# A change to a kernel

A Trainium2 kernel in raw Bass. Each change is traced through the code before it is run; then its result is given, and at the end why.

## The inputs

From the reference program:

~~~python
D_MODEL = 1024
BATCH = 1
SEQ = 256
DEPTH = 2
N_EVEN = (DEPTH + 1) // 2
N_ODD = DEPTH // 2
N_VRES = max(N_EVEN - 1, 0)
MIX_HALF = D_MODEL // 2
RW_WIDTH = MIX_HALF
RW_HEAD_DIM = 64
RW_HEADS = RW_WIDTH // RW_HEAD_DIM
RW_DECAY_RANK = 64
RW_ICLR_RANK = 64
RW_GATE_RANK = 128
RW_VRES_RANK = 32
RW_SHIFT_COLS = 3 * RW_WIDTH + RW_DECAY_RANK + RW_ICLR_RANK + RW_GATE_RANK
RW_SPLITS = (RW_WIDTH, 2 * RW_WIDTH, 3 * RW_WIDTH, 3 * RW_WIDTH + RW_DECAY_RANK,
             3 * RW_WIDTH + RW_DECAY_RANK + RW_ICLR_RANK)
RW_LN_EPS = 64e-5
POOL_WIDTH = MIX_HALF
POOL_WINDOWS = (2, 4, 8, 16)
POOL_GROUPS = len(POOL_WINDOWS)
POOL_GROUP_DIM = POOL_WIDTH // POOL_GROUPS
EVEN_IN = RW_SHIFT_COLS + POOL_WIDTH
EVEN_MIX = RW_WIDTH + POOL_WIDTH
DA_WIDTH = MIX_HALF
DA_HEAD_DIM = 64
DA_VALUE_DIM = 2 * DA_HEAD_DIM
DA_HEADS = DA_WIDTH // DA_VALUE_DIM
DA_QK_COLS = DA_HEADS * 2 * DA_HEAD_DIM
ROPE_THETA = 10000.0
Q_BLOCK = 128
SUBLN_EPS = 1e-5
S5_WIDTH = MIX_HALF
def setup_inputs(seed=0):
    out = dict(first_inputs(seed))
    for name, value in second_inputs(seed + 1).items():
        if name != "x":
            out[name + "_2"] = value
    return out
def setup_inputs(seed=0):
    import zlib
    import numpy as np
    out = dict(_drawn_inputs(seed))
    spreads = {}
    factors = {'rw_a0': 2.94,
     'rw_ln_g': 3.434,
     'rw_ln_b': 2.908,
     'da_q_norm': 4.146,
     'da_k_norm': 6.255,
     'da_lam_q1': 3.899,
     'da_lam_k1': 5.083,
     'da_subln': 4.423,
     's5_a_re': 64.0,
     's5_a_im': 24.928,
     's5_log_step': 23.016,
     's5_b_re': 25.064,
     's5_b_im': 30.112,
     's5_c_re': 25.528,
     's5_c_im': 28.512,
     'moe_b_group': 3.385,
     'moe_b_expert': 3.596,
     'conv_b_2': 3.132,
     'd_skip_2': 6.34,
     'ssd_norm_w_2': 4.168,
     'norm_ffn_w_2': 2.98,
     'final_norm_w_2': 8.259}
    for name, (base, spread) in spreads.items():
        noise = np.random.default_rng([zlib.crc32(name.encode()), seed]).standard_normal(out[name].shape)
        drawn = base * np.exp(spread * noise) if base else spread * noise
        out[name] = jnp.asarray(drawn.astype(out[name].dtype))
    for name, factor in factors.items():
        out[name] = (out[name] * factor).astype(out[name].dtype)
    return out
~~~

## The kernel

This version passes the check below. Parts that the changes do not touch are left out, as marked.

~~~python
import math
from contextlib import ExitStack, contextmanager
import numpy as np
import concourse.bass as bass
from concourse import mybir
from concourse.alu_op_type import AluOpType as ALU
F32 = mybir.dt.float32
F32R = mybir.dt.float32r
ACT = mybir.ActivationFunctionType
AX = mybir.AxisListType
MUL, ADD, SUB, MAX, MIN = ALU.mult, ALU.add, ALU.subtract, ALU.max, ALU.min
T = 256
# ... lines 13 to 30 left out
    at, out = 0, {}
# ... lines 32 to 111 left out
        self.ps, self.order = ps, list(order)
# ... lines 113 to 144 left out
def half2(p):
    return p.rearrange("p (a b) -> p a b", a=2)
class Kernel:
    def __init__(self, nc, ctx, Wd, Pd, x_in, out_d, stages):
        self.stages, self.Wd, self.Pd, self.x_in, self.out_d = stages, Wd, Pd, x_in, out_d
        def sb(name, n, t=F32):
            return ctx.enter_context(nc.sbuf_tensor(name, [128, n], t))
        def sem(name):
            return ctx.enter_context(nc.semaphore(name))
# ... lines 154 to 171 left out
        self.ps = ctx.enter_context(nc.psum_tensor("ps", [128, 8, 512], F32))
        self.banks, self.low, self.high = (Banks(self.ps, range(*r)) for r in ((0, 8), (0, 4), (4, 8)))
# ... lines 174 to 177 left out
        self.at = {}
# ... lines 179 to 181 left out
        self.offs, at = [], 0
        for _, k, n in self.chunks:
# ... lines 184 to 226 left out
    def aside(self, sem):
# ... lines 228 to 231 left out
        for st, before in (("moe0", "even"), ("moe1", "odd")):
            if st in self.stages:
                done = before in self.stages or None
                for name, at, when in areas[st]:
                    out[f"{st}_{name}"] = (self.AR[:, at:at + SLOT], sem(f"s_{st}_{name}"), done and when)
                r, when = (self.CS_T[:, 1440:1728], None) if st == "moe0" else (self.CS_T[:, 0:288], done and "odd roped1")
                if st == "moe1":
                    at = norm_bufs(self, st).end + MOE_SMALL
                    out[st + "_u0_0"] = ((self.AR[:, at:at + 3072], self.CS_T[:, 288:1312]), sem(f"s_{st}_u0_0"),
# ... lines 241 to 243 left out
    def restart(self):
        for s in self.sig.values():
            s.total, s.n = s.n, 0
        for banks in (self.banks, self.low, self.high):
            banks.clear()
        self.cut = {"a": 0, "v": 0}
    def keep(self, name, of):
        b = of.of[name]
        self.banks.of[name] = b
        for banks in (self.banks, self.low, self.high):
            if b in banks.order:
                banks.held[b] = name
    def after(self, name):
        if self.counting:
            return self.s_in, 1
        return self.at[name]
# ... lines 260 to 269 left out
        _, k, m = self.chunks[i]
# ... lines 271 to 276 left out
        at = PT[name][0]
# ... lines 278 to 285 left out
class Area:
    def __init__(self, of, at=0, end=NA):
        self.of, self.at, self.end = of, at, end
    def __call__(self, *shape, of=None):
        n = int(np.prod(shape))
        a, self.at = self.at, self.at + n
        assert self.at <= self.end, self.at
# ... lines 293 to 302 left out
    before = K.stage_before(st)
# ... lines 304 to 306 left out
def weave(*parts):
    parts = list(parts)
    while parts:
        parts = [g for g in parts if next(g, 1) is None]
def bank(K, pe, name, of=None):
# ... lines 312 to 321 left out
def s5_top():
    return NA - 8192
def s5_bufs(K):
    b, buf = Box(), Area(K.CS_T, 1408, 1946)
# ... lines 326 to 328 left out
    buf = Area(K.AR, s5_top() - 2048)
# ... lines 330 to 354 left out
    S, b = K.sig[st, "dve"], s5_bufs(K)
# ... lines 356 to 358 left out
    def tt(out, x, y, op):
        v.tensor_tensor(out, x, y, op).then_inc(*S.up())
# ... lines 361 to 423 left out
    S, b = K.sig[st, "act"], s5_bufs(K)
# ... lines 425 to 438 left out
def norm_bufs(K, st):
    b, late = Box(), st[:3] in ("hyb", "ffn", "fin")
    area = Area(K.AR, NA - 2056 if late else 2048)
# ... lines 442 to 445 left out
    before = K.stage_before(st)
# ... lines 447 to 449 left out
def squares_act(K, a, st, t, n):
    S, b = K.sig[st, "act"], norm_bufs(K, st)
    half_ready(K, a, st, t, n)
    cs, ss = slice(n * 512, (n + 1) * 512), [b.ss[:, i:i + 1] for i in (2 * t, 2 * t + 1, 4 + t)]
# ... lines 454 to 460 left out
def early_squares_act(K, a, st, c, junk, up, now):
    b, cs = norm_bufs(K, st), slice(512 * (c - 1), 256 * (c + 1))
# ... lines 463 to 470 left out
def last_squares_act(K, a, st, t):
    S, b = K.sig[st, "act"], norm_bufs(K, st)
# ... lines 473 to 475 left out
    part, mean = b.ss[:, 2 * t + 1:2 * t + 2], b.ss[:, 4 + t:5 + t]
    a.activation(b.xn[:, t, 768:1024], K.X[:, t, 768:1024], ACT.Square, accum_out=part).then_inc(*S.up())
    a.wait_ge(*S.now())
    a.activation(mean, part, ACT.Sqrt, bias=mean, scale=1.0 / 1024).then_inc(*S.up(f"{st} root{t}"))
def root_ready_act(K, a, st):
    S = K.sig[st, "act"]
# ... lines 482 to 487 left out
    S, b = K.sig[st, "act"], norm_bufs(K, st)
# ... lines 489 to 510 left out
    S, b = K.sig[st, "dve"], norm_bufs(K, st)
# ... lines 512 to 517 left out
    S, b = K.sig[st, "dve"], norm_bufs(K, st)
# ... lines 519 to 534 left out
def norm_pe(K, pe, st):
    S, b, ident = K.sig[st, "pe"], norm_bufs(K, st), K.par("ident", 0, 128)
    of, p = K.high if K.stage_before(st) == "odd" else K.banks, {}
# ... lines 538 to 556 left out
def norm_T_dve(K, v, st):
    S, g = K.sig[st, "dve"], "g_" + st
    norm_dve(K, v, st)
    params_ready(K, v, st)
    for k in (0, 4):
        p = K.banks[f"{st} nT{k}"]
        v.wait_ge(*K.after(f"{st} nT{k}"))
        v.tensor_scalar(K.HT[:, k, :], p[:, 0:256], K.par(g, k), None, MUL).then_inc(*S.up())
        v.tensor_scalar(K.HT[:, k + 1, :], p[:, 256:512], K.par(g, k + 1), None, MUL).then_inc(
            *S.up(f"{st} nT{k} read"))
def norm_T_act(K, a, st):
    S, g = K.sig[st, "act"], "g_" + st
    norm_act(K, a, st)
    params_ready(K, a, st)
    for k in (2, 6):
        p = K.banks[f"{st} nT{k}"]
        a.wait_ge(*K.after(f"{st} nT{k}"))
        a.activation(K.HT[:, k, :], p[:, 0:256], ACT.Copy, scale=K.par(g, k)).then_inc(*S.up())
        a.activation(K.HT[:, k + 1, :], p[:, 256:512], ACT.Copy, scale=K.par(g, k + 1)).then_inc(
# ... lines 576 to 579 left out
def moe_bufs(K, st):
    b = norm_bufs(K, st)
    buf = Area(K.AR, b.end, NA - 3 * SLOT)
# ... lines 583 to 590 left out
    b.XGs = [K.HT[:, i:i + 4, :].rearrange("p a (b c) -> p (a b) c", b=2) for i in (0, 4)]
    b.SG = [buf(512)]
    assert buf.at <= b.end + MOE_SMALL
    buf.at = b.end + MOE_SMALL
# ... lines 595 to 598 left out
    b.YS = [K.AR[:, i:i + 1024].rearrange("p (a b) -> p a b", a=2) for i in (0, 1024)]
# ... lines 600 to 607 left out
def turn_pe(K, pe, st):
    S, ident = K.sig[st, "pe"], K.par("ident", 0, 128)
    of = K.high if K.stage_before(st) in ("even", "odd") else K.banks
# ... lines 611 to 618 left out
def turned(K, st, t, n):
    return K.HT[:, 4 * n:4 * n + 4, t * 128:(t + 1) * 128], K.banks[f"{st} T{t}{n}"].rearrange("p (k n) -> p k n", k=4)
def turn_dve(K, v, st):
    S = K.sig[st, "dve"]
# ... lines 623 to 625 left out
    for n in range(2):
        dst, src = turned(K, st, 0, n)
# ... lines 628 to 630 left out
def turn_act(K, a, st):
    S = K.sig[st, "act"]
# ... lines 633 to 638 left out
    for n in range(2):
        dst, src = turned(K, st, 1, n)
# ... lines 641 to 643 left out
def moe_pe(K, pe, st):
    S, b, l = K.sig[st, "pe"], moe_bufs(K, st), int(st[-1])
# ... lines 646 to 649 left out
    for t in range(2):
        p = bank(K, pe, f"{st} r{t}")
        for k in range(8):
            if k % 4 == 0:
                pe.wait_ge(*K.after(f"{st} T{t}{k // 4} read"))
            r = pe.matmul(p[:, 0:36], K.HT[:, k, t * 128:(t + 1) * 128], c[:, k, :], start=k == 0, stop=k == 7)
        r.then_inc(*S.up(f"{st} r{t}", f"free {st}_r"))
    p = bank(K, pe, st + " pos")
    for _ in range(3):
# ... lines 659 to 678 left out
    for q in range(NE // 4):
# ... lines 680 to 683 left out
        for part in "gu":
            p = bank(K, pe, f"{st} {part}{q}")
            for c in range(4):
                if part == "g" and (c % 2 == 0 or q == 0):
                    pe.wait_ge(*K.after(f"{st} x{q}{2 * c} read"))
                name = f"{st}_{part}{q}_{c}"
# ... lines 690 to 696 left out
                r.then_inc(*S.up("free " + name, f"{st} {part}{q}"))
                if part == "g" and q == 0 and c < 2:
                    gather(0, 2 * c + 4, 2)
            if part == "g" and q == 0:
# ... lines 701 to 738 left out
    for c in range(4):
        name = f"{st}_d{q}_{c}"
        w, cs = K.chunk(name), slice(c * 256, (c + 1) * 256)
# ... lines 742 to 758 left out
def moe_act(K, a, st):
    S, b, l = K.sig[st, "act"], moe_bufs(K, st), int(st[-1])
# ... lines 761 to 765 left out
    beside = s5_pre_act(K, a, st) if K.stage_after(st) == "odd" else iter(())
    for q in range(NE // 4):
# ... lines 768 to 773 left out
        a.activation(b.SC[u], half2(K.banks[f"{st} sT{q}"][:, 0:256]), ACT.Copy).then_inc(*S.up(f"{st} sT{q} read"))
        next(beside, None)
# ... lines 776 to 779 left out
        next(beside, None)
# ... lines 781 to 788 left out
    next(beside, None)
    over_act(K, a, st, l, flag)
def moe_dve(K, v, st):
    S, b, l = K.sig[st, "dve"], moe_bufs(K, st), int(st[-1])
# ... lines 793 to 865 left out
    v.tensor_tensor(b.POS, half2(pos[:, 0:64]), b.Sf, MUL).then_inc(*S.up(st + " pos read"))
# ... lines 867 to 913 left out
    beside = s5_pre_dve(K, v, st) if K.stage_after(st) == "odd" else iter(())
    for q in range(NE // 4):
# ... lines 916 to 931 left out
        next(beside, None)
# ... lines 933 to 944 left out
        next(beside, None)
# ... lines 946 to 952 left out
    next(beside, None)
    over_dve(K, v, st, l, flag)
def over_bufs(K):
    b, A = Box(), K.AR
# ... lines 957 to 966 left out
def over_path(K, e, st, name, flag, hint=None):
# ... lines 968 to 977 left out
    dve, act, pe, _ = K.over[l]
# ... lines 979 to 981 left out
def over_pe(K, pe, st, l, flag, hint):
    b, (dve, act, done, dma), HT = over_bufs(K), K.over[l], K.HT
    with over_path(K, pe, st, "pe", flag, hint):
        xn = norm_bufs(K, st).xn
        for k in range(8):
            for t in range(2):
                r = pe.transpose(K.ps[:, k // 2, k % 2 * 256 + t * 128:k % 2 * 256 + t * 128 + 128],
# ... lines 989 to 991 left out
        for e in range(NE):
# ... lines 993 to 995 left out
            for i in range(4):
                for k in range(8):
                    pe.matmul(K.ps[:, i, 0:256], b.wg[:, k, i * 128:(i + 1) * 128], HT[:, k, :], start=k == 0, stop=k == 7)
                for k in range(8):
                    r = pe.matmul(K.ps[:, 4 + i, 0:256], b.wu[:, k, i * 128:(i + 1) * 128], HT[:, k, :], start=k == 0,
# ... lines 1001 to 1003 left out
            for t in range(2):
                for n in range(2):
                    for k in range(4):
                        r = pe.matmul(K.ps[:, 2 * t + n, :], b.hi[:, k, t * 128:(t + 1) * 128],
# ... lines 1008 to 1010 left out
def over_act(K, a, st, l, flag):
    b, (dve, done, pe, dma) = over_bufs(K), K.over[l]
    with over_path(K, a, st, "act", flag):
        a.wait_ge(pe, 1)
        for k in range(8):
            a.activation(K.HT[:, k, :], K.ps[:, k // 2, k % 2 * 256:k % 2 * 256 + 256], ACT.Copy,
                         scale=K.par("g_" + st, k)).then_inc(done, 1)
        for e in range(NE):
# ... lines 1019 to 1021 left out
            a.activation(b.sg, K.ps[:, 0:4, 0:256], ACT.Silu).then_inc(done, 1)
        over_end(K, a, l)
        nxt, at = K.stage_after(st), 8 + NE
# ... lines 1025 to 1029 left out
def over_dve(K, v, st, l, flag):
    b, (done, act, pe, dma), G = over_bufs(K), K.over[l], kept_gates(K, l)
    with over_path(K, v, st, "dve", flag):
        for e in range(NE):
            v.wait_ge(act, e + 9)
            v.tensor_tensor(b.hi, K.ps[:, 4:8, 0:256], b.sg, MUL).then_inc(done, 1)
            for t in range(2):
                v.wait_ge(pe, 8 * e + 7 + 2 * t)
                v.scalar_tensor_tensor(out=K.X[:, t, :], in0=K.ps[:, 2 * t:2 * t + 2, :].rearrange("p n d -> p (n d)"),
                                       scalar=G[:, t, e:e + 1], in1=K.X[:, t, :], op0=MUL, op1=ADD).then_inc(done, 1)
        over_end(K, v, l)
def over_sp(K, sp, st, l):
    b, (dve, act, pe, dma) = over_bufs(K), K.over[l]
    with over_path(K, sp, st, "sp", over_flag(K, sp, st, l)):
        for e in range(NE):
            q, j = e // 4, e % 4
            sp.wait_ge(pe, 8 * e + 1)
            for part, dst in ((0, b.wg), (4, b.wu), (8, b.wd)):
                for c in range(4):
                    o = K.offs[K.index[f"{st}_{'gud'[part // 4]}{q}_{c}"]]
                    if part == 8 and q == NE // 4 - 1:
# ... lines 1051 to 1053 left out
                    src = K.Wd[o:o + 128 * SLOT].rearrange("(p k n) -> p k n", p=128, k=8 if part < 8 else 4)
                    if part < 8:
# ... lines 1056 to 1061 left out
def c2(v):
    return v.rearrange("p (c n) -> p c n", c=2)
def even_bufs(K):
    b, cv, buf = Box(), K.consts("even_c"), Area(K.AR)
# ... lines 1066 to 1072 left out
    buf.at = base
# ... lines 1074 to 1083 left out
    buf.at = late
# ... lines 1085 to 1092 left out
    ht, slot = Area(K.HT.rearrange("p k t -> p (k t)")), Area(K.RING, 2 * SLOT + 288, 3 * SLOT)
# ... lines 1094 to 1107 left out
def half_bufs(s, hf):
    h = Box()
    h.cs = slice(2 * hf, 2 * hf + 2)
# ... lines 1111 to 1116 left out
def staggered(parts):
    parts, t = list(parts), 0
    while parts:
        parts = [(at, g) for at, g in parts if t < at or next(g, 1) is None]
# ... lines 1121 to 1138 left out
def even_pe(K, pe, st):
    S, b = K.sig[st, "pe"], even_bufs(K)
# ... lines 1141 to 1144 left out
    def proj(i):
        pe.wait_ge(*K.landed(f"even_in{i}"))
        for j in range(0, 4 if i < 4 else 2, 2):
            for _ in proj_T_pe(K, pe, S, f"even_in{i}", j * 128, K.HT, 8, f"even u{i * 4 + j}", j == 2 or i == 4,
                               first=st if i == 3 and j == 0 else None):
                pass
# ... lines 1151 to 1162 left out
    for j in (0, 2):
        pw, pa, pg = (bank(K, pe, f"even {n}{j}") for n in "wag")
        pe.wait_ge(*K.after("even gate"))
        for i in range(2):
            cs, o = slice((j + i) * 128, (j + i + 1) * 128), slice(i * 256, (i + 1) * 256)
# ... lines 1168 to 1171 left out
        for i in range(2):
            cs, o = slice((j + i) * 128, (j + i + 1) * 128), slice(i * 256, (i + 1) * 256)
# ... lines 1174 to 1186 left out
    def chunks(hp):
        s = b.sets[hp % 2]
        halves = [(half_bufs(s, hf), hf, f"even {hp}{hf} ") for hf in range(2)]
        late = K.high if hp == 3 else K.banks
        yield
        yield
        for h, hf, nm in halves:
            def ar(c):
                return s.AHRH[:, :, (2 * hf + c) * 64:(2 * hf + c + 1) * 64]
            def bi(c):
                at = b.aa_at + hp * 256 + (2 * hf + c) * 64
                d = b.i2_at - at
                return K.AR[:, at:at + 2 * d].rearrange("p (x d) -> p x d", x=2)[:, :, 0:64]
# ... lines 1200 to 1319 left out
        for name, ready, x in ((f"even mean{hp}", f"even y{hp}2 read", b.YT[:, hp, :]),
                               (f"even var{hp}", f"even squares{hp}", b.Y2[hp])):
# ... lines 1322 to 1365 left out
def even_act(K, a, st):
    S, b = K.sig[st, "act"], even_bufs(K)
    begin(K, a, st)
    norm_T_act(K, a, st)
    def proj(i):
        for j in range(0, 4 if i < 4 else 2, 2):
            f = i * 4 + j
            a.wait_ge(*K.after(f"even u{f}"))
            a.activation(b.U[:, f:f + 2, :], half2(K.banks[f"even u{f}"]), ACT.Copy).then_inc(*S.up(f"even u{f} read"))
# ... lines 1375 to 1382 left out
    for j in (0, 2):
        a.wait_ge(*K.after(f"even a{j}"))
        for i in range(2):
            o = slice(i * 256, (i + 1) * 256)
# ... lines 1387 to 1391 left out
        a.activation(b.GG[:, j:j + 2, :], half2(K.banks[f"even g{j}"]), ACT.Copy).then_inc(*S.up(f"even g{j} read"))
# ... lines 1393 to 1403 left out
    def decays(hp):
        s = b.sets[hp % 2]
        a.wait_ge(*K.after(f"even logs{hp}"))
        a.activation(b.LD[:, hp, :], b.LD[:, hp, :], ACT.Exp, scale=-decay).then_inc(*S.up(f"even beside{hp}"))
# ... lines 1408 to 1411 left out
    def chunks(hp):
# ... lines 1413 to 1423 left out
        for h, hf, nm in halves:
            p = K.banks[nm + "B"]
            copy(s.VS[:, h.cs, :], c2(p[:, 256:384]), nm + "D", nm + "VS")
            copy(s.BS[:, h.cs, :], c2(p[:, 384:512]), nm + "D")
# ... lines 1428 to 1434 left out
        for h, hf, nm in halves:
            copy(h.D4, c2(K.banks[nm + "D4"][:, 0:256]), nm + "D4", nm + "D4 read")
# ... lines 1437 to 1440 left out
        for h, hf, nm in halves:
            copy(h.D8, c2(K.banks[nm + "D8"][:, 0:256]), nm + "D8", nm + "D8 read")
        yield
        yield
        for h, hf, nm in halves:
            copy(h.G, c2(K.banks[nm + "GX"][:, 0:256]), nm + "GX", nm + "G")
            copy(h.GT, c2(K.banks[nm + "GT"][:, 0:256]), nm + "GT", nm + "GT read")
        yield
        for h, hf, nm in halves:
            copy(h.G2T, c2(K.banks[nm + "G2"][:, 0:256]), nm + "G2", nm + "G2 read")
# ... lines 1451 to 1470 left out
def even_dve(K, v, st):
    S, b = K.sig[st, "dve"], even_bufs(K)
    def own():
        v.wait_ge(*S.now())
    def tt(out, x, y, op, *names):
        v.tensor_tensor(out, x, y, op).then_inc(*S.up(*names))
# ... lines 1477 to 1510 left out
    for j in (0, 2):
        v.wait_ge(*K.after(f"even ks{j}"))
        v.tensor_scalar(b.TM2[:, j:j + 2, :], half2(K.banks[f"even ks{j}"]), 1e-24, None, MAX).then_inc(
# ... lines 1514 to 1529 left out
    def decays(hp):
        s = b.sets[hp % 2]
        for c in range(4):
            o = slice(c * 64, (c + 1) * 64)
# ... lines 1534 to 1537 left out
    def values(hp):
        spread(b.sets[hp % 2].B[3], c4(b.VV[:, hp, :]), b.mB, f"even vF{hp}")
    def factors(hp):
        s = b.sets[hp % 2]
        wait(f"even beside{hp}")
# ... lines 1543 to 1567 left out
    values(0)
    mix(10)
    own()
    for j in (0, 2):
        wait(f"even bs{j}")
        tt(b.BON[:, j:j + 2, :], half2(K.banks[f"even bs{j}"]), b.VV[:, j:j + 2, :], MUL, f"even bs{j} read")
    def chunks(hp):
        s = b.sets[hp % 2]
        halves = [(half_bufs(s, hf), hf, f"even {hp}{hf} ") for hf in range(2)]
        if hp:
            decays(hp)
            values(hp)
# ... lines 1580 to 1605 left out
        for h, hf, nm in halves:
# ... lines 1607 to 1612 left out
            spread(h.Kb, c2(pC[:, hf * 128:hf * 128 + 128]), b.mB, f"even C{hp} read")
        yield
        for h, hf, nm in halves:
            wait(nm + "LV")
            v.tensor_copy(s.XX[:, h.cs, 64:128], c2(K.banks[nm + "LV"][:, 0:128])).then_inc(*S.up(nm + "LV read"))
# ... lines 1618 to 1622 left out
        for e in ("E4", "E8"):
            for h, hf, nm in halves:
                wait(nm + e)
                tt(h.ET, c2(K.banks[nm + e][:, 0:256]), h.ET, ADD, f"{nm}{e} read")
            yield
        for h, hf, nm in halves:
            wait(nm + "G")
            v.tensor_copy(s.XX[:, h.cs, :], c2(K.banks[nm + "GX"][:, 256:512])).then_inc(*S.up(nm + "GX read"))
# ... lines 1631 to 1633 left out
        for x in ("X1", "X2"):
            for h, hf, nm in halves:
                wait(nm + x)
                tt(s.XX[:, h.cs, :], c2(K.banks[nm + x][:, 0:256]), s.XX[:, h.cs, :], ADD, f"{nm}{x} read")
# ... lines 1638 to 1645 left out
        for h, hf, nm in halves:
            p = K.banks[nm + "M"]
            wait(nm + "M")
            tt(s.CS[:, h.cs, :], c2(p[:, 128:256]), s.CS[:, h.cs, :], ADD)
            tt(s.QS[:, h.cs, :], c2(p[:, 0:128]), c4(s.rh)[:, h.cs, :], ADD)
# ... lines 1651 to 1653 left out
            v.tensor_copy(s.CS[:, h.cs, :], c2(p[:, 256:384])).then_inc(
# ... lines 1655 to 1672 left out
        tt(b.Y2[hp], Y, Y, MUL, f"even squares{hp}")
# ... lines 1674 to 1697 left out
def odd_bufs(K):
# ... lines 1699 to 1701 left out
    buf = Area(K.AR, 0, s5_top())
    b.OT, b.U5, b.QK = buf(8, 256), buf(4, 256), buf(8, 256)
    b.Y5 = b.OT[:, 4:8, :]
    b.RS, b.SQ = b.OT[:, 0:4, :], buf(4, 256)
    b.YO = b.SQ
# ... lines 1707 to 1713 stand in the diff
        b.PR += [K.AR[:, o:o + 256].rearrange("p (m n) -> p m n", m=2),
                 K.AR[:, o + 256:o + 768].rearrange("p (m n) -> p m n", m=2)]
    b.AT = [Y1[:, 2 * i:2 * i + 2, :] for i in range(2)]
    b.sB = K.chunk("s5_B")[:, 0, :].rearrange("p (r i n) -> p r i n", r=2, i=16)
    b.sC = K.chunk("s5_C")[:, 0, :].rearrange("p (r i n) -> p r i n", r=2, i=16)
# ... lines 1719 to 1721 left out
def proj_T_pe(K, pe, S, chunk, c0, rhs, n_k, name, freed, of=None, first=None):
    w, p = K.chunk(chunk), bank(K, pe, name, of)
    for n in range(2):
        if n:
            yield
        for k in range(n_k):
            if first and not n:
                wait_features(K, pe, first, k)
            r = pe.matmul(p[:, n * 256:(n + 1) * 256], w[:, k, c0 + n * 128:c0 + n * 128 + 128], rhs[:, k, :],
                          start=k == 0, stop=k == n_k - 1)
    r.then_inc(*S.up(name, *(["free " + chunk] if freed else [])))
# ... lines 1733 to 1741 left out
def odd_pe(K, pe, st):
    S, b = K.sig[st, "pe"], odd_bufs(K)
    ident, ones, ones64 = (K.par(n, 0, 128) for n in ("ident", "ones", "ones64"))
    norm_pe(K, pe, st)
    def inputs(j):
        w, p = K.chunk("odd_in3"), bank(K, pe, f"odd u{j}", K.high)
        pe.wait_ge(*K.landed("odd_in3"))
        for k in range(8):
            if j == 0:
                wait_features(K, pe, st, k)
            r = pe.matmul(p[:, 0:256], w[:, k, j * 128:j * 128 + 128], K.HT[:, k, :], start=k == 0, stop=k == 7)
        r.then_inc(*S.up(f"odd u{j}", "free odd_in3"))
    def states(q):
        p = [bank(K, pe, f"odd b{q}{i}", K.low) for i in range(4)]
        if q == 0:
            pe.wait_ge(*K.landed("s5_B"))
# ... lines 1758 to 1765 stand in the diff
        p = bank(K, pe, f"odd c{q}", K.high)
        pe.wait_ge(*K.after(f"odd z{q}"))
        for i, (part, x) in enumerate(((0, b.TA), (1, b.TB), (1, b.Y[q % 2]), (0, b.Z[q % 2]))):
            for m in range(4):
                r = pe.matmul(p[32 * m:32 * m + 32, 0:256], b.sC[:, part, q * 4 + m, :], x[:, m, :], start=i == 0,
                              stop=i == 3)
# ... lines 1772 to 1779 stand in the diff
            pe.wait_ge(*K.after(f"odd sq{i}{j}"))
            for ii in range(2):
                r = pe.matmul(p[:, ii * 256:(ii + 1) * 256], ones64, b.SQ[:, j + ii, :], start=True, stop=True)
            r.then_inc(*S.up(f"odd qs{i}{j}"))
    def turn(i):
        for j in (0, 2):
            p = bank(K, pe, f"odd rot{i}{j}", K.high)
            if j == 0:
                pe.wait_ge(*K.after(f"odd normed{i}"))
                pe.wait_ge(*K.const_landed("odd_c"))
            for ii in range(2):
                r = pe.matmul(p[:, ii * 256:(ii + 1) * 256], b.RT, b.QK[:, 4 * i + j + ii, :], start=True, stop=True)
            r.then_inc(*S.up(f"odd rot{i}{j}"))
    def values(t):
# ... lines 1794 to 1799 stand in the diff
        h, q = divmod(n, 2)
        nk, p = (q + 1) * 128, [bank(K, pe, f"odd s{n}{m}", K.low) for m in range(2)]
        if n == 0:
            pe.wait_ge(*K.after("odd roped1"))
        for m in range(2):
            ms = slice(m * 64, (m + 1) * 64)
            r = pe.matmul(p[m][:, 0:nk], b.QK[ms, h, q * 128:(q + 1) * 128], b.QK[ms, 4 + h, 0:nk], start=True,
                          stop=True)
        r.then_inc(*S.up(f"odd s{n}"))
    def transposed(n):
        p = bank(K, pe, f"odd aT{n}", K.high)
# ... lines 1811 to 1814 left out
    def weighted(h):
        at, p = b.AT[h % 2], bank(K, pe, f"odd av{h}", K.high)
# ... lines 1817 to 1819 left out
        pe.matmul(p[:, 0:256], b.VT[:, 0, h * 128:(h + 1) * 128], at[:, 0, :], start=True, stop=False)
        pe.matmul(p[:, 128:256], b.VT[:, 1, h * 128:(h + 1) * 128], at[:, 1, 128:256], start=False,
                  stop=True).then_inc(*S.up(f"odd av{h}"))
    def head_squares(j):
        p = bank(K, pe, f"odd os{j}", K.high)
        pe.wait_ge(*K.after(f"odd osq{j + 1}"))
        for i in range(2):
            r = pe.matmul(p[:, i * 256:(i + 1) * 256], ones, b.QK[:, j + i, :], start=True, stop=True)
        r.then_inc(*S.up(f"odd os{j}"))
    def gate(j):
        pe.wait_ge(*K.landed("glu"))
        pe.wait_ge(*K.after("odd gelu"))
        for _ in proj_T_pe(K, pe, S, "glu", j * 128, b.Y5, 4, f"odd glu{j}", j == 2, K.high):
            pass
# ... lines 1834 to 1840 left out
        pe.wait_ge(*K.after(ready))
        for k in ks:
            r = pe.matmul(acc[n], b.OT[:, k, t * 128:(t + 1) * 128], w[:, k, :], start=k == 4, stop=k == 3)
        if ks[-1] == 3:
            r.then_inc(*S.up(f"odd out{i}{t}", f"free odd_out{i}"))
    def out_states(n):
# ... lines 1847 to 1873 stand in the diff
    scores(2)
    scores(3)
    transposed(0)
    scores(4)
    gate(0)
    transposed(1)
# ... lines 1880 to 1906 left out
def odd_act(K, a, st):
    S, b = K.sig[st, "act"], odd_bufs(K)
    def own():
        a.wait_ge(*S.now())
    if st not in K.stages[1:]:
        a.wait_ge(K.s_in, 16)
        for _ in s5_pre_act(K, a, st):
            pass
    norm_T_act(K, a, st)
    a.wait_ge(*K.after("odd nT6"))
    def inputs(j):
        a.wait_ge(*K.after(f"odd u{j}"))
        a.activation(b.U5[:, j, :], K.high[f"odd u{j}"][:, 0:256], ACT.Copy).then_inc(*S.up(f"odd u{j} read"))
# ... lines 1920 to 1927 stand in the diff
        for j in (0, 2):
            a.wait_ge(*K.after(f"odd qs{i}{j}"))
            if i and j == 0:
                a.wait_ge(*K.after("odd normed0"))
            a.activation(b.RS[:, j:j + 2, :], half2(K.high[f"odd qs{i}{j}"]), ACT.Ln, bias=K.par("eps6"),
                         scale=1.0 / 64).then_inc(*S.up(f"odd qs{i}{j} read"))
        own()
        a.activation(b.RS, b.RS, ACT.Exp, scale=-0.5).then_inc(*S.up(f"odd rs{i}"))
# ... lines 1936 to 1942 stand in the diff
        for m in range(2):
            i = 2 * n + m
            a.activation(b.PR[n][:, m, :], b.PR[n][:, m, :], ACT.Exp, bias=b.mx[:, i:i + 1],
                         accum_out=b.sm[:, i:i + 1]).then_inc(*S.up(f"odd e{n}"))
    def transposed(n):
        h, q = divmod(n, 2)
        p = K.high[f"odd aT{n}"][:, 0:(q + 1) * 128].rearrange("p (a b) -> p a b", a=q + 1)
        a.wait_ge(*K.after(f"odd aT{n}"))
        a.activation(b.AT[h % 2][:, 0:q + 1, q * 128:(q + 1) * 128], p, ACT.Copy).then_inc(*S.up(f"odd aT{n} read"))
    def weighted(h):
        p = K.high[f"odd av{h}"][:, 0:256]
        a.wait_ge(*K.after(f"odd av{h}"))
        a.activation(b.QK[:, h, :], p, ACT.Square).then_inc(*S.up(f"odd osq{h}"))
        a.activation(b.YO[:, h, :], p, ACT.Copy).then_inc(*S.up(f"odd av{h} read"))
    def head_rstd(j):
# ... lines 1958 to 1960 left out
        a.activation(b.RS[:, j:j + 2, :], half2(K.high[f"odd os{j}"]), ACT.Ln, bias=K.par("eps5"),
# ... lines 1962 to 1964 left out
    def gate(j):
        a.wait_ge(*K.after(f"odd glu{j}"))
        a.activation(b.U5[:, j:j + 2, :], half2(K.high[f"odd glu{j}"]), ACT.Tanh).then_inc(*S.up(f"odd glu{j} read"))
# ... lines 1968 to 1970 left out
    query_key(0, 0)
    query_key(0, 2)
    inputs(3)
    rstd(0)
    query_key(1, 0)
    query_key(1, 2)
    rstd(1)
    values(0)
    values(1)
    a.wait_ge(*K.after("odd y3"))
    a.wait_ge(*K.after("odd normed1"))
    a.activation(b.RS, b.Y5, ACT.Square).then_inc(*S.up("odd y squares"))
# ... lines 1983 to 2008 left out
def odd_dve(K, v, st):
    S, b = K.sig[st, "dve"], odd_bufs(K)
# ... lines 2011 to 2013 left out
    def tt(out, x, y, op, *names):
        v.tensor_tensor(out, x, y, op).then_inc(*S.up(*names))
    if st not in K.stages[1:]:
        v.wait_ge(K.s_in, 16)
        for _ in s5_pre_dve(K, v, st):
            pass
# ... lines 2020 to 2031 left out
    tt(c_re, c_re, crb, MUL)
    tt(c_im, x1, x3, ADD)
    v.tensor_scalar(b.sd, K.par("s5_d", 0, 4), 0.25, None, MUL).then_inc(*S.up())
    v.tensor_scalar(b.sl, K.par("subln"), 1.0 - LAM_INIT, None, MUL).then_inc(*S.up())
    own()
# ... lines 2037 to 2043 stand in the diff
        own()
        tt(Y, Y, Z, ADD)
        if q:
            v.wait_ge(*K.after(f"odd c{q - 1}"))
        tt(b.TB, im, s.CS[q], MUL)
        tt(b.TA, re, s.SN[q], MUL, *(f"odd b{q}{i} read" for i in range(4)))
# ... lines 2050 to 2065 left out
    def outputs(q):
        v.wait_ge(*K.after(f"odd c{q}"))
        v.scalar_tensor_tensor(out=b.Y5[:, q, :], in0=b.U5[:, q, :], scalar=b.sd[:, q:q + 1],
                               in1=K.high[f"odd c{q}"][:, 0:256], op0=MUL, op1=ADD).then_inc(
            *S.up(f"odd c{q} read", f"odd y{q}"))
    def normed(i):
        X4 = b.QK[:, 4 * i:4 * i + 4, :]
        v.wait_ge(*K.after(f"odd qk{i}2 read"))
        v.wait_ge(*K.after(f"odd rs{i}"))
# ... lines 2075 to 2089 stand in the diff
        if n == 0:
            v.wait_ge(*K.after("odd c3"))
        two = K.low.of.get(f"odd s{n}0", 0)
        v.scalar_tensor_tensor(out=pr, in0=K.ps[:, two:two + 2, 0:nk], scalar=0.125,
                               in1=b.mask[:, 256 - nk:256].unsqueeze(1).broadcast_to([128, 2, nk]), op0=MUL,
                               op1=ADD).then_inc(*S.up(f"odd s{n}0 read", f"odd s{n}1 read"))
# ... lines 2096 to 2109 left out
                               op1=ADD).then_inc(*S.up(f"odd a{n}"))
    def heads(j):
        v.wait_ge(*K.after(f"odd av{j + 1} read"))
        v.wait_ge(*K.after(f"odd ors{j}"))
        v.scalar_tensor_tensor(out=b.OT[:, j:j + 2, :], in0=b.YO[:, j:j + 2, :], scalar=b.sl, in1=b.RS[:, j:j + 2, :],
                               op0=MUL, op1=MUL).then_inc(*S.up(f"odd heads{j}"))
# ... lines 2116 to 2123 stand in the diff
    roped(0)
    turned_in(3)
    outputs(2)
    scanned(3, 1)
    roped(1)
    outputs(3)
    largest(0)
    largest(1)
    v.wait_ge(*K.after("odd y squares"))
# ... lines 2133 to 2148 left out
    v.scalar_tensor_tensor(out=b.Y5, in0=b.U5, scalar=1.0, in1=b.Y5, op0=ADD, op1=MUL).then_inc(*S.up("odd mixed"))
# ... lines 2150 to 2160 left out
    at = 4096 * (1 + j // 2 % 2)
# ... lines 2162 to 2189 left out
def mm_cut(K, pe, S, out, j, name, first=None):
# ... lines 2191 to 2201 left out
def proj_pe(K, pe, S, j, name, fine=False, first=None, of=None):
    p = bank(K, pe, name, of)
    for n in range(2):
        for _ in mm_cut(K, pe, S, p[:, n * 256:(n + 1) * 256], j + n, name, None if n else first):
# ... lines 2206 to 2209 left out
def proj_beside(K, e, S, j, cut, todo=(), fine=False):
# ... lines 2211 to 2221 left out
def pair_pe(K, pe, S, out, j, t, n, name):
    hi, lo = K.WS[j // 2 % 2]
    ts = slice(t * 128, (t + 1) * 128)
# ... lines 2225 to 2230 left out
def norm_HL_act(K, a, st, first):
    S, g = K.sig[st, "act"], "g_" + st
    norm_act(K, a, st)
    if after_moe(K, st):
        if K.stage_before(st):
            assert K.place[f"moe1_d{NE // 4 - 1}_2"] == FEW + 1
# ... lines 2237 to 2246 left out
    S, g = K.sig[st, "dve"], "g_" + st
# ... lines 2248 to 2258 left out
def hyb_bufs(K, st):
# ... lines 2260 to 2268 left out
    buf = Area(K.AR)
# ... lines 2270 to 2272 left out
    buf.at = base
# ... lines 2274 to 2277 left out
    r.Y, r.SQ = buf(4, 256), buf(4, 256)
# ... lines 2279 to 2282 left out
    buf.at = base
# ... lines 2284 to 2289 left out
    s.Y, s.SQ = buf(4, 256), buf(4, 256)
# ... lines 2291 to 2293 left out
    s.DT, s.CST, s.E1, s.E2 = (s.SQ[0:64, i, :] for i in range(4))
# ... lines 2295 to 2298 left out
    s.SGM = K.AR[:, base:base + 2048].rearrange("p (a b) -> p a b", a=8)
# ... lines 2300 to 2306 left out
def pause():
    pass
def late(h):
    for _ in range(2 if h == 3 else 0):
        yield
def apart(h):
    for _ in range(1 if h < 3 else 0):
# ... lines 2314 to 2332 left out
def hyb_pe(K, pe, st):
    S, b = K.sig[st, "pe"], hyb_bufs(K, st)
# ... lines 2335 to 2345 left out
    def ret_in(h):
        c = K.first_tile[f"{st}_qk{h}"]
        for which in range(2):
            yield from proj_pe(K, pe, S, c + 2 * which, f"{st} qk{h}{which}", first=None if h or which else st)
# ... lines 2350 to 2361 left out
    def ret_do(h):
        QR, KR, VT = r_.QRs[h % 2], r_.KRs[h % 2], r_.VTs[h % 2]
# ... lines 2364 to 2372 left out
        for j in (0, 2):
# ... lines 2374 to 2377 left out
            for i in range(2):
                d = slice((j + i) * 128, (j + i + 1) * 128)
                pe.matmul(p[:, i * 256:(i + 1) * 256], VT[:, 0, d], r_.PTs[:, 0:256], start=True, stop=False)
                r = pe.matmul(p[:, i * 256 + 128:(i + 1) * 256], VT[:, 1, d], r_.PTs[:, 256:384], start=False, stop=True)
# ... lines 2382 to 2385 left out
        yield from sums(r_.SQ, f"r{h}", inner(h))
# ... lines 2387 to 2390 left out
    def gates(gn):
        for i in range(2):
            c = K.first_tile[f"{st}_{gn}{i}"]
            for j in (0, 2):
                yield from proj_pe(K, pe, S, c + j, f"{st} {gn}{i}{j}", of=K.high)
                yield
    def merge(on, done, half):
        for i in range(4):
            j = merge_tile(K, st, on, half, i)
            p = K.banks[f"{st} {on}{i}"] if half else bank(K, pe, f"{st} {on}{i}", K.high)
# ... lines 2401 to 2419 left out
    for _ in merge("ro", "rend", 1):
        pass
# ... lines 2422 to 2439 left out
    def ssd_do(g):
# ... lines 2441 to 2469 left out
        for hp in range(4):
# ... lines 2471 to 2477 left out
            for i in range(2):
                xc = slice((2 * hp + i) * 64, (2 * hp + i + 1) * 64)
# ... lines 2480 to 2485 left out
        yield from sums(s_.SQ, f"s{g}", inner(g))
# ... lines 2487 to 2493 left out
    for _ in merge("so", "send", 1):
        pass
    for i in range(2):
        j = K.first_tile[f"{st}_wo{i}"]
        acc = [bank(K, pe, f"{st} wo{i}{t}") for t in range(2)]
        for kh in range(2):
# ... lines 2500 to 2503 left out
            for t in range(2):
                ts = slice(t * 128, (t + 1) * 128)
# ... lines 2506 to 2512 left out
def hyb_act(K, a, st):
    S, b = K.sig[st, "act"], hyb_bufs(K, st)
# ... lines 2515 to 2519 left out
    def rstd(o, name, ready, later, between=()):
        a.wait_ge(*K.after(ready))
        a.activation(o.SQ, o.Y, ACT.Square).then_inc(*S.up(f"{st} sq{name}"))
        for _ in range(later):
# ... lines 2524 to 2535 left out
    def ret_in(h):
        VT, SG = r_.VTs[h % 2], r_.SGs[h % 2]
# ... lines 2538 to 2542 left out
        for j in (0, 2):
# ... lines 2544 to 2547 left out
            a.activation(VT[:, :, j * 128:j * 128 + 256], half2(K.banks[f"{st} v{h}{j}"]), ACT.Copy).then_inc(
# ... lines 2549 to 2551 left out
        for j in (0, 2):
# ... lines 2553 to 2556 left out
            a.activation(SG[:, j:j + 2, :], half2(K.banks[f"{st} g{h}{j}"]), ACT.Tanh, scale=0.5).then_inc(
                *S.up(f"{st} tg{h}{j}"))
            yield
    def ret_do(h):
        yield
        yield
        for j in (0, 2):
# ... lines 2564 to 2567 left out
            a.activation(r_.Y[:, j:j + 2, :], half2(K.banks[f"{st} pv{h}{j}"]), ACT.Copy).then_inc(
# ... lines 2569 to 2574 left out
    def gates(gn, dst):
        for i in range(2):
            c = K.first_tile[f"{st}_{gn}{i}"]
            for j in (0, 2):
                yield from proj_beside(K, a, S, c + j, cut_act)
                a.wait_ge(*K.after(f"{st} {gn}{i}{j}"))
                a.activation(dst[:, i * 4 + j:i * 4 + j + 2, :], half2(K.banks[f"{st} {gn}{i}{j}"]), ACT.Tanh,
                             scale=0.5).then_inc(*S.up(f"{st} {gn}{i}{j} read"))
                yield
    def merge(on, half):
        for i in range(4):
# ... lines 2586 to 2590 left out
            if on == "so" and half:
                sl = slice(2 * i, 2 * i + 2)
# ... lines 2593 to 2598 left out
    for _ in merge("ro", 1):
        pass
# ... lines 2601 to 2611 left out
    def ssd_in(g):
# ... lines 2613 to 2615 left out
        for n, name in enumerate((f"xs{g}", f"xs{g}", f"bc{g}")):
# ... lines 2617 to 2629 left out
            a.activation(s_.UB[:, 2 * n:2 * n + 2, 3:259], half2(K.banks[f"{st} u{g}{n}"]), ACT.Copy).then_inc(
# ... lines 2631 to 2633 left out
        for j in (0, 2):
# ... lines 2635 to 2638 left out
            a.activation(ZS[:, j:j + 2, :], half2(K.banks[f"{st} z{g}{j}"]), ACT.Tanh, scale=0.5).then_inc(
# ... lines 2640 to 2677 left out
    for _ in merge("so", 1):
        pass
# ... lines 2680 to 2683 left out
def hyb_dve(K, v, st):
    S, b = K.sig[st, "dve"], hyb_bufs(K, st)
# ... lines 2686 to 2690 left out
    def lower(o, g, name):
        sl = slice(4 * g, 4 * g + 4)
# ... lines 2693 to 2695 left out
    def squares(o, name):
        v.wait_ge(*K.after(f"{st} sq{name}"))
        v.tensor_tensor(o.SQ[:, 0:2, :], o.SQ[:, 0:2, :], o.SQ[:, 2:4, :], ADD).then_inc(*S.up())
        own()
        v.tensor_tensor(o.SQ[:, 0, :], o.SQ[:, 0, :], o.SQ[:, 1, :], ADD).then_inc(*S.up(f"{st} sum{name}"))
# ... lines 2701 to 2704 left out
    def ret_in(h):
        SG = r_.SGs[h % 2]
        c = K.first_tile[f"{st}_qk{h}"]
        for which, dst, sc in ((0, r_.QRs[h % 2], 1.0), (1, r_.KRs[h % 2], 1.0 / 16)):
            yield from proj_beside(K, v, S, c + 2 * which, cut_dve)
            p = half2(K.banks[f"{st} qk{h}{which}"])
            v.wait_ge(*K.after(f"{st} qk{h}{which}"))
# ... lines 2712 to 2715 left out
            v.scalar_tensor_tensor(out=r_.T2, in0=p, scalar=sc, in1=b.sinT.unsqueeze(1).broadcast_to([128, 2, 256]),
                                   op0=MUL, op1=MUL).then_inc(*S.up(f"{st} qk{h}{which} read"))
# ... lines 2718 to 2728 left out
        for j in (0, 2):
            yield from proj_beside(K, v, S, c + j, cut_dve)
            silu(SG[:, j:j + 2, :], half2(K.banks[f"{st} g{h}{j}"]), f"{st} tg{h}{j}", f"{st} g{h}{j} read")
            yield
    def ret_do(h):
        SG = r_.SGs[h % 2]
# ... lines 2735 to 2743 left out
        squares(r_, f"r{h}")
# ... lines 2745 to 2775 left out
    def merged(on, i):
        sl = slice(2 * i, 2 * i + 2)
        p = half2(K.banks[f"{st} {on}{i}"])
# ... lines 2779 to 2798 left out
    for _ in merge("ro", 1):
        pass
# ... lines 2801 to 2825 left out
    def ssd_in(g):
# ... lines 2827 to 2847 left out
        for j in (0, 2):
            yield from proj_beside(K, v, S, c + j, cut_dve, todo, True)
            silu(ZS[:, j:j + 2, :], half2(K.banks[f"{st} z{g}{j}"]), f"{st} tz{g}{j}", f"{st} z{g}{j} read")
# ... lines 2851 to 2855 left out
    def ssd_do(g):
        CV, ZS = s_.CVs[g % 2], s_.ZSs[g % 2]
        if g == 0:
            v.wait_ge(*K.after(st + " dc"))
            v.tensor_copy(s_.DC, half2(K.banks[st + " dc"][:, 0:128])).then_inc(*S.up(st + " dc read"))
# ... lines 2861 to 2890 left out
        squares(s_, f"s{g}")
# ... lines 2892 to 2906 left out
    for _ in merge("so", 1):
        pass
# ... lines 2909 to 2918 left out
def ffn_bufs(K):
    b, buf = Box(), Area(K.AR)
# ... lines 2921 to 2923 left out
def ffn_pe(K, pe, st):
    S, b = K.sig[st, "pe"], ffn_bufs(K)
    norm_pe(K, pe, st)
    for i in range(11):
        c = K.first_tile[f"{st}_gu{i}"]
        for j, part in ((0, "g"), (2, "u")):
            for _ in proj_pe(K, pe, S, c + j, f"{st} {part}{i}", first=None if i or j else st):
                pass
    acc = {(t, n): bank(K, pe, f"{st} d{t}{n}") for t in range(2) for n in range(2)}
    for i in range(11):
# ... lines 2934 to 2938 left out
        for t in range(2):
            ts = slice(t * 128, (t + 1) * 128)
            for n in range(2):
                o, cc = acc[t, n], slice(n * 512, (n + 1) * 512)
# ... lines 2943 to 2950 left out
def ffn_act(K, a, st):
    S, b = K.sig[st, "act"], ffn_bufs(K)
    norm_HL_act(K, a, st, st + "_gu0")
    for i in range(11):
        c = K.first_tile[f"{st}_gu{i}"]
        for _ in proj_beside(K, a, S, c, cut_act):
            pass
# ... lines 2958 to 2962 left out
        a.activation(b.SG[i % 2], half2(K.banks[f"{st} g{i}"]), ACT.Silu).then_inc(*S.up(f"{st} g{i} read"))
        for _ in proj_beside(K, a, S, c + 2, cut_act):
            pass
# ... lines 2966 to 2972 left out
def ffn_dve(K, v, st):
    S, b = K.sig[st, "dve"], ffn_bufs(K)
    norm_HL_dve(K, v, st, st + "_gu0")
    for i in range(11):
        c = K.first_tile[f"{st}_gu{i}"]
        for j in (0, 2):
            for _ in proj_beside(K, v, S, c + j, cut_dve):
                pass
        v.wait_ge(*K.after(f"{st} u{i}"))
        v.wait_ge(*K.after(f"{st} g{i} read"))
        v.tensor_tensor(b.FF[i % 2], half2(K.banks[f"{st} u{i}"]), b.SG[i % 2], MUL).then_inc(*S.up(f"{st} u{i} read"))
        v.wait_ge(*K.after(f"{st} fh{i}"))
        f = slice(2 * i, 2 * i + 2)
# ... lines 2986 to 2998 left out
def sp_program(K, sp):
# ... lines 3000 to 3021 left out
        at = 0
# ... lines 3023 to 3029 left out
    for t in range(2):
        for n in range(2):
            cs = slice(n * 512, (n + 1) * 512)
# ... lines 3033 to 3037 left out
def fin_half_dve(K, v, st, t):
    S, b = K.sig[st, "dve"], norm_bufs(K, st)
# ... lines 3040 to 3043 left out
    for n in range(2):
        cs = slice(n * 512, (n + 1) * 512)
# ... lines 3046 to 3121 left out
        K = Kernel(nc, ctx, Wd, Pd, x_in, out_d, stages)
        for p in (pe_program, dve_program, act_program, pool_program, sp_program):
            p(K, Count())
        K.counting = False
# ... lines 3126 to 3148 left out
def pack_chunk(name, inp):
# ... lines 3150 to 3209 left out
    if name.startswith("odd_in"):
# ... lines 3211 to 3215 left out
    if name in ("s5_B", "s5_C"):
        o = np.zeros((128, 2, 16, 128 if name == "s5_B" else 32), f)
        for r, part in enumerate(("re", "im")):
            m = inp[("s5_b_" if name == "s5_B" else "s5_c_") + part][0]
            for g in range(32):
                i, gg = g // 2, g % 2
                ch, s = 16 * gg, 64 * gg
                if name == "s5_B":
                    ch += 32 * (i % 4)
                    o[ch:ch + 16, r, i, s:s + 64] = m[g].T
                else:
                    o[s:s + 64, r, i, ch:ch + 16] = m[g].T
# ... lines 3228 to 3230 left out
    if name.startswith("hyb"):
# ... lines 3232 to 3256 left out
        if k == "qk":
# ... lines 3258 to 3282 left out
        at, n = PT[name]
# ... lines 3284 to 3314 left out
    at = 0
# ... lines 3316 to 3334 left out
~~~

## The check

Each version is built for the chip and then run in the instruction-level simulator with its race detector on. The run must end, and the outputs must be finite and agree with the reference within bounds. A version can fail by a data race, a semaphore race, a deadlock, NaN or inf, wrong values, a read of memory that it has not written, or a refusal by the build. The simulator fills memory that was never written with NaN and refuses most reads of bytes that still belong to an earlier tile.

## Change 1, to the kernel above

~~~diff
--- before.py
+++ after.py
@@ -1707,7 +1707,9 @@
     at = buf.at
     Y0, b.TA, b.TB, Z0, Y1, Z1 = (buf(4, 256) for _ in range(6))
     b.Y, b.Z = (Y0, Y1), (Z0, Z1)
-    b.VT = K.AR[:, at:at + 1024].rearrange("p (t n) -> p t n", t=2)
+    assert buf.at + 1024 <= s5_top()
+    b.VT = K.AR[:, buf.at:buf.at + 1024].rearrange("p (t n) -> p t n", t=2)
+    b.TV = buf(4, 256)
     b.PR = []
     for h in range(4):
         o = at + 1024 + 768 * h
@@ -1758,8 +1760,8 @@
         pe.wait_ge(*K.after(f"odd u{q} read"))
         for part in range(2):
             for j in range(4):
-                o = p[2 * part + j // 2]
-                r = pe.matmul(o[:, j % 2 * 256:j % 2 * 256 + 256], b.sB[:, part, q * 4 + j, :], b.U5[:, q, :], start=True,
+                ch = slice(32 * j, 32 * j + 32)
+                r = pe.matmul(p[j][:, part * 256:part * 256 + 256], b.sB[ch, part, q * 4 + j, :], b.U5[ch, q, :], start=True,
                               stop=True)
         r.then_inc(*S.up(f"odd b{q}", "free s5_B"))
     def outputs(q):
@@ -1772,8 +1774,7 @@
         r.then_inc(*S.up(f"odd c{q}", "free s5_C"))
     def query_key(i, j):
         pe.wait_ge(*K.landed(f"odd_in{i}"))
-        for _ in proj_T_pe(K, pe, S, f"odd_in{i}", j * 128, K.HT, 8, f"odd qk{i}{j}", j == 2, K.high):
-            pass
+        yield from proj_T_pe(K, pe, S, f"odd_in{i}", j * 128, K.HT, 8, f"odd qk{i}{j}", j == 2, K.high)
     def squares(i):
         for j in (0, 2):
             p = bank(K, pe, f"odd qs{i}{j}", K.high)
@@ -1794,6 +1795,8 @@
         w, p = K.chunk("odd_in2"), bank(K, pe, f"odd v{t}", K.high)
         pe.wait_ge(*K.landed("odd_in2"))
         for k in range(8):
+            if k == 3:
+                yield
             r = pe.matmul(p, K.HT[:, k, t * 128:(t + 1) * 128], w[:, k, :], start=k == 0, stop=k == 7)
         r.then_inc(*S.up(f"odd v{t}", "free odd_in2"))
     def scores(n):
@@ -1847,27 +1850,30 @@
         out(n, "odd mixed", range(4, 8))
     def out_heads(n, j):
         out(n, f"odd heads{j}", range(j, j + 2))
+    def beside(part, *others):
+        next(part)
+        for do, i in others:
+            do(i)
+        for _ in part:
+            pass
     inputs(0)
     states(0)
     inputs(1)
     inputs(2)
     states(1)
-    query_key(0, 0)
-    outputs(0)
-    query_key(0, 2)
+    beside(query_key(0, 0))
+    beside(query_key(0, 2), (outputs, 0))
     inputs(3)
     states(2)
     squares(0)
-    outputs(1)
-    query_key(1, 0)
+    beside(query_key(1, 0), (outputs, 1))
     states(3)
+    beside(query_key(1, 2))
+    squares(1)
     turn(0)
-    outputs(2)
-    query_key(1, 2)
-    squares(1)
-    values(0)
+    beside(values(0), (outputs, 2))
+    beside(values(1))
     turn(1)
-    values(1)
     outputs(3)
     scores(0)
     scores(1)
@@ -1920,8 +1926,6 @@
     def query_key(i, j):
         p = half2(K.high[f"odd qk{i}{j}"])
         a.wait_ge(*K.after(f"odd qk{i}{j}"))
-        if i and j == 0:
-            a.wait_ge(*K.after("odd roped0"))
         a.activation(b.SQ[:, j:j + 2, :], p, ACT.Square).then_inc(*S.up(f"odd sq{i}{j}"))
         a.activation(b.QK[:, i * 4 + j:i * 4 + j + 2, :], p, ACT.Copy).then_inc(*S.up(f"odd qk{i}{j} read"))
     def rstd(i):
@@ -1936,7 +1940,7 @@
     def values(t):
         a.wait_ge(*K.after(f"odd v{t}"))
         if t == 0:
-            a.wait_ge(*K.after("odd c2"))
+            a.wait_ge(*K.after("odd roped0"))
         a.activation(b.VT[:, t, :], K.high[f"odd v{t}"], ACT.Copy).then_inc(*S.up(f"odd v{t} read"))
     def exp(n):
         a.wait_ge(*K.after(f"odd mx{n}"))
@@ -2037,7 +2041,7 @@
     tt(c_re, c_re, x2, SUB)
     def turned_in(q):
         Y, Z = b.Y[q % 2], b.Z[q % 2]
-        re, im = (K.ps[:, i:i + 2, :].rearrange("p b (a n) -> p (b a) n", a=2) for i in (0, 2))
+        re, im = (K.ps[:, 0:4, i:i + 256] for i in (0, 256))
         v.wait_ge(*K.after(f"odd b{q}"))
         tt(Y, re, s.CS[q], MUL)
         tt(Z, im, s.SN[q], MUL)
@@ -2075,15 +2079,15 @@
         v.scalar_tensor_tensor(out=X4, in0=X4, scalar=K.par("kn" if i else "qn"), in1=b.RS, op0=MUL, op1=MUL).then_inc(
             *S.up(f"odd normed{i}"))
     def roped(i):
-        X4 = b.QK[:, 4 * i:4 * i + 4, :]
+        X4, turned = b.QK[:, 4 * i:4 * i + 4, :], b.SQ if i else b.TV
         for j in (0, 2):
             v.wait_ge(*K.after(f"odd rot{i}{j}"))
-            v.tensor_tensor(b.SQ[:, j:j + 2, :], half2(K.high[f"odd rot{i}{j}"]),
+            v.tensor_tensor(turned[:, j:j + 2, :], half2(K.high[f"odd rot{i}{j}"]),
                             b.sinT.unsqueeze(1).broadcast_to([128, 2, 256]), MUL).then_inc(*S.up(f"odd rot{i}{j} read"))
         v.wait_ge(*K.after(f"odd normed{i}"))
         tt(X4, X4, b.cosT.unsqueeze(1).broadcast_to([128, 4, 256]), MUL)
         own()
-        tt(X4, X4, b.SQ, ADD, f"odd roped{i}")
+        tt(X4, X4, turned, ADD, f"odd roped{i}")
     def largest(n):
         nk, pr = (n % 2 + 1) * 128, b.PR[n]
         v.wait_ge(*K.after(f"odd s{n}"))
@@ -2116,8 +2120,8 @@
     turned_in(0)
     scanned(0)
     turned_in(1)
+    outputs(0)
     scanned(1)
-    outputs(0)
     turned_in(2)
     outputs(1)
     scanned(2, 0)
~~~

### Trace

1. The hunks in order.
 - `odd_bufs`: `b.VT` moves from `at` (the bytes of `Y0`) to the first bytes after the six scan buffers. A new `b.TV` is given the same bytes. An assert bounds both by `s5_top()`.
 - `states`: contraction over 32 partitions `ch`, and output j in bank `p[j]` with real and imaginary in its two halves.
 - `query_key` and `values` on PE become generators. `beside` drives them and puts `outputs` in the middle. The PE order changes.
 - ACT `query_key`: the wait on `odd roped0` goes. ACT `values(0)` waits on `odd roped0` instead of `odd c2`.
 - `turned_in`: `re` and `im` become column halves of banks 0 to 3.
 - `roped(0)` uses `TV`; `roped(1)` keeps `SQ`.
 - DVE issues `outputs(0)` before `scanned(1)`.

2. Layout. With `at` as base: Y0 at +0, TA +1024, TB +2048, Z0 +3072, Y1 +4096, Z1 +5120, end +6144. `TV` and `VT` both take +6144 to +7168. `PR` runs from `at + 1024` to `at + 4096`, over TA, TB and Z0 as before, and `AT` lies in Y1. Neither touches the new range. `buf = Area(K.AR, 0, s5_top())` and the new assert keep the range below `s5_top()`. The value of NA is not printed, so the sum cannot be formed.

3. Who else uses that range? `s5_bufs` starts at `s5_top() - 2048`. `s.CS[q]` and `s.SN[q]` are 1024 columns for each of four q, 8192 together, which fits `s5_top()` to NA exactly; the 2048 below would be scratch of the preparation. That preparation comes before the stage's DVE scans and its ACT projections. The first write of `TV` waits on `odd rot00`, which follows PE work fed by those ACT projections, so such scratch is dead. The areas that `aside` gives to moe1 are partly in left-out lines; their overlap with the new range cannot be tested and stays a residual risk.

4. Does the 32-row contraction lose terms? `pack_chunk` has `ch = 16 * gg` plus `32 * (i % 4)`, with i = q*4+j, so i % 4 = j. The nonzero rows of `o[ch:ch + 16, r, i, ...]` are 32j to 32j+31. For j=0 that is 0:32, for j=3 it is 96:128. All other rows were zero, so the sum is unchanged. Both operands start at 32j, one of the row tile starts 0/32/64/96 that the Trainium skill's TensorE page gives.

5. Row tiles may run at once; do two of them share a bank? The skill's PSUM page says that two different row tiles must not write one bank together. Part 0 writes j=0..3 to banks p[0]..p[3], columns 0:256. Part 1 writes the same j to the same p[j], columns 256:512. Bank p[j] therefore sees only row tile j. The old `p[2 * part + j // 2]` would have paired row tiles 0 and 1; the new index is what keeps them apart. Each output is one start-and-stop matmul, so a cleared written bit costs nothing. The increment rides the last matmul, and the skill says matmuls complete in program order.

6. `turned_in` reads `K.ps[:, 0:4, 0:256]` and `[:, 0:4, 256:512]`, shape [128,4,256], where index m is bank m. This matches output j in p[j] with p covering the four `K.low` banks, numbers 0 to 3. Each DVE instruction has one PSUM input. The last of the four products, `TA`, carries all four `odd b{q}{i} read` names, and `states(q+1)` takes the banks after them.

7. PE generators. `next(part)` on `query_key` runs the landed wait, takes the bank, and does half n=0 up to the `yield` at n=1; that group is closed. `outputs` then uses another high bank. For `values`, k=0..2 run, then `outputs(2)`, then k=3..7 finish. The open group keeps its own bank, so the start flag of `outputs(2)` clears other bits. `beside` drains every part, and all six calls (00, 02, 10, 12, v0, v1) go through it.

8. High banks, supposing rotation over 4 to 7 from u0 (the allocator is left out): u0 4, u1 5, u2 6, qk00 7, qk02 4, c0 5, u3 6, qs00 7, qs02 4, qk10 5, c1 6, qk12 7, qs10 4, qs12 5, rot00 6, rot02 7, v0 4, c2 5, v1 6, rot10 7, rot12 4, c3 5. Could any reuse close a cycle?
 - qk10 needs c0 read: DVE `outputs(0)`, which needs only c0, which needs z0. It now comes before `scanned(1)`, so it is no later than before.
 - c1 needs u3 read and z1; `scanned(1)` follows `outputs(0)`. Fine.
 - rot00 needs c1 read: DVE `outputs(1)`, before `scanned(2, 0)`.
 - c2 needs qs12 read: ACT `rstd(1)`, which waits on `odd normed0`. Only `scanned(2, 0)` carries the query/key index 0 ahead of `roped(0)`; the body is left out, and `odd normed0` must precede `roped(0)` as it waits on it.
 - v1 needs rot00 read: `roped(0)`, whose inputs rot00 and rot02 are already issued.
 - rot12 needs v0 read: ACT `values(0)` waits on `odd roped0`, which does not need rot12.

9. DVE waits. `turned_in(3)` waits on `odd c2`; PE `outputs(2)` needs z2 from `scanned(2, 0)`, earlier on DVE. `roped(0)` needs `turn(0)`, which PE reaches after `states(3)` (fed by `turned_in(2)`), qk12 and `squares(1)`. `squares(1)` needs ACT `query_key(1, *)`, which no longer waits on roped0. Had that wait stayed, PE's new order would have been a cycle: squares(1) on roped0, roped0 on turn(0). Its removal closes this.

10. Is the removed wait needed for data? ACT overwrites `SQ` in `query_key(1, 0)`. Earlier readers are `squares(0)` matmuls, and ACT's `rstd(0)` has waited on `odd qs00` and `odd qs02`. The other earlier user was `roped(0)`, now in `TV`. `roped(1)` writes `SQ` only after `odd rot10`, which follows `squares(1)` on PE. Closed. `QK` halves 0:4 and 4:8 stay separate.

11. `TV` against `VT`. DVE writes both pairs of `TV`, `own()` waits, then the ADD reads it and signals `odd roped0`. ACT writes `VT` after `a.wait_ge(*K.after("odd roped0"))`. The dropped `odd c2` wait protected Y0, which VT has left. Y0 is rewritten by `turned_in(2)` after `turned_in(1)` waited on c0. VT is read by `weighted`, with no later `TV` write.

12. Ring order. First uses on PE remain odd_in3, s5_B, odd_in0, s5_C, odd_in1, odd_in2. `outputs(0)` falls inside qk02, after odd_in0 is already in use, so no new load order is demanded.

13. Weighing: banks, row tiles, waits and buffers agree in the printed code. The riskiest new access is ACT's write of `VT` over `TV`, closed by the `odd roped0` wait. What remains open is a moe1 prefetch over the new range, in left-out lines. The forecast is a pass.

Verdict before the run: it passes the check (chance of passing: 77 in 100).

### Result

The version passed the check. It also gave the right result on a Trainium2 chip.

## Why change 1 passed

A near version deadlocked:

~~~text
DeadlockException: Deadlock detected!
simulate(): machine quiescent with 27 timeline(s) still parked — deadlock:
  core 0 I-23517: parked on SemWait { wait: SyncWait { sync_type: semaphore, id: 126, ant_name: Some("odd_pe"), wait_mode: sem_ge_imm, wait_value: Some(23), wait_reg: None }, receive_overhead_ns: 7 }
  core 0 I-26716: parked on SemWait { wait: SyncWait { sync_type: semaphore, id: 127, ant_name: Some("odd_dve"), wait_mode: sem_ge_imm, wait_value: Some(77), wait_reg: None }, receive_overhead_ns: 8 }
[cut]
~~~

From that version to this one:

~~~diff
--- before.py
+++ after.py
@@ -1710,4 +1710,5 @@
     assert buf.at + 1024 <= s5_top()
     b.VT = K.AR[:, buf.at:buf.at + 1024].rearrange("p (t n) -> p t n", t=2)
+    b.TV = buf(4, 256)
     b.PR = []
     for h in range(4):
@@ -1926,6 +1927,4 @@
         p = half2(K.high[f"odd qk{i}{j}"])
         a.wait_ge(*K.after(f"odd qk{i}{j}"))
-        if i and j == 0:
-            a.wait_ge(*K.after("odd roped0"))
         a.activation(b.SQ[:, j:j + 2, :], p, ACT.Square).then_inc(*S.up(f"odd sq{i}{j}"))
         a.activation(b.QK[:, i * 4 + j:i * 4 + j + 2, :], p, ACT.Copy).then_inc(*S.up(f"odd qk{i}{j} read"))
@@ -1941,4 +1940,6 @@
     def values(t):
         a.wait_ge(*K.after(f"odd v{t}"))
+        if t == 0:
+            a.wait_ge(*K.after("odd roped0"))
         a.activation(b.VT[:, t, :], K.high[f"odd v{t}"], ACT.Copy).then_inc(*S.up(f"odd v{t} read"))
     def exp(n):
@@ -2079,13 +2080,13 @@
             *S.up(f"odd normed{i}"))
     def roped(i):
-        X4 = b.QK[:, 4 * i:4 * i + 4, :]
+        X4, turned = b.QK[:, 4 * i:4 * i + 4, :], b.SQ if i else b.TV
         for j in (0, 2):
             v.wait_ge(*K.after(f"odd rot{i}{j}"))
-            v.tensor_tensor(b.SQ[:, j:j + 2, :], half2(K.high[f"odd rot{i}{j}"]),
+            v.tensor_tensor(turned[:, j:j + 2, :], half2(K.high[f"odd rot{i}{j}"]),
                             b.sinT.unsqueeze(1).broadcast_to([128, 2, 256]), MUL).then_inc(*S.up(f"odd rot{i}{j} read"))
         v.wait_ge(*K.after(f"odd normed{i}"))
         tt(X4, X4, b.cosT.unsqueeze(1).broadcast_to([128, 4, 256]), MUL)
         own()
-        tt(X4, X4, b.SQ, ADD, f"odd roped{i}")
+        tt(X4, X4, turned, ADD, f"odd roped{i}")
     def largest(n):
         nk, pr = (n % 2 + 1) * 128, b.PR[n]
~~~

The riskiest place is the cycle that the new PE order invites: `squares(1)` now precedes `turn(0)`. `squares(1)` first needs `odd sq10` from ACT `query_key(1, 0)`; `roped(0)` on DVE needs `odd rot00` from `turn(0)`. If ACT first waits on `odd roped0`, nobody can move.

The near version had that: `roped(0)` wrote `b.SQ`, and ACT kept `a.wait_ge(*K.after("odd roped0"))`. Its message shows a wait for `odd_pe` 23 and one for `odd_dve` 77. Counting PE signals from `u0` to `rot00` gives 19; with one each for four `nT` transposes (`norm_pe` is left out) that is 23, so the first is likely DVE's wait on `odd rot00`, the second likely ACT's on `odd roped0`. PE's own wait is not printed.

`b.TV` lets the wait go: `roped(0)` no longer touches `b.SQ`, `squares(0)` is covered by `rstd(0)`'s waits on `odd qs0{j}`, and `roped(1)` writes `b.SQ` after `odd rot10`, behind `squares(1)`. `TV` shares bytes with `VT`, so ACT `values(0)` waits on `odd roped0`. In the old order `turn(0)` came before `squares(1)`, which kept the same wait harmless. The deciding rule, in-order engines with a cyclic wait, comes from code and message.

The trace in hindsight. The forecast was right. Step 9 decided it: it named the cycle, squares(1) on roped0 and roped0 on turn(0), that the near version ran into, and step 10 showed the removed wait was not needed for data. Step 11 closed the `TV`/`VT` alias. Step 3 rested on left-out bodies of `s5_bufs` and `aside`; step 8 supposed the bank rotation and the place of `odd normed0`. The pass settles the moe1 overlap and bank-cycle doubts for this run in the simulator; the chip run gave the right result too.

To carry over. When PE work is reordered across a rotary and a squares step that share a buffer, follow each kept cross-engine wait round PE, ACT and DVE for a cycle. If a separate buffer allows the wait to go, check the readers and writers of both the old buffer and the bytes the new one shares.
